# A change to a kernel

A Trainium2 kernel in raw Bass. Each change is traced through the code before it is run; then its result is given, and at the end why.

## The inputs

From the reference program:

~~~python
D_MODEL = 1024
BATCH = 1
SEQ = 256
DEPTH = 1
DEC_BATCH = 1
DEC_SEQ = 512
PAST_LEN = 128
RET_HEADS = 8
RET_DK = 64
RET_DV = 64
RET_WIDTH = RET_HEADS * RET_DV
RET_CHUNK = 128
ROPE_BASE = 10000.0
HG_HEADS = 4
HG_DK = 128
HG_DV = 128
HG_KDIM = HG_HEADS * HG_DK
HG_WIDTH = HG_HEADS * HG_DV
HG_CHUNK = 64
HG_SUB = 8
D_FF = 2816
CONV_W = 3
EPS = 1e-6
IN_SPLITS = (RET_HEADS * RET_DK, RET_HEADS * RET_DK, RET_WIDTH, RET_WIDTH,
             HG_KDIM, HG_KDIM, HG_KDIM, HG_WIDTH, HG_WIDTH, D_MODEL, D_MODEL)
D_IN = 2 * RET_HEADS * RET_DK + 2 * RET_WIDTH + 3 * HG_KDIM + 2 * HG_WIDTH + 2 * D_MODEL
F32 = jnp.float32
kernel_name = "hybrid_retention_hgrn2_convffn_encoder"
_drawn_inputs = setup_inputs
def setup_inputs(seed: int = 0) -> dict:
    key = jax.random.key(seed)
    ks = jax.random.split(key, 16)
    def dense(k, shape, fan_in):
        return jax.random.normal(k, shape, F32) * fan_in ** -0.5
    def gain(k, shape):
        return 1.0 + 0.02 * jax.random.normal(k, shape, F32)
    return {
        "x_prompt": jax.random.normal(ks[0], (BATCH, SEQ, D_MODEL), F32),
        "x_sample": jax.random.normal(ks[1], (DEC_BATCH, DEC_SEQ, D_MODEL), F32),
        "w_in": dense(ks[2], (DEPTH, D_MODEL, D_IN), D_MODEL),
        "lower_bounds": 0.1 * jax.random.normal(ks[3], (DEPTH + 1, 2, HG_KDIM), F32),
        "w_ret_norm": gain(ks[4], (DEPTH, RET_WIDTH)),
        "w_hg_norm": gain(ks[5], (DEPTH, HG_WIDTH)),
        "w_ret_up": dense(ks[6], (DEPTH, RET_WIDTH, D_MODEL), RET_WIDTH),
        "w_hg_up": dense(ks[7], (DEPTH, HG_WIDTH, D_MODEL), HG_WIDTH),
        "w_out": dense(ks[8], (DEPTH, D_MODEL, D_MODEL), D_MODEL),
        "norm_mix": gain(ks[9], (DEPTH, D_MODEL)),
        "norm_ffn": gain(ks[10], (DEPTH, D_MODEL)),
        "w_ffn_in": dense(ks[11], (DEPTH, D_MODEL, 2 * D_FF), D_MODEL),
        "conv_w": dense(ks[12], (DEPTH, CONV_W, D_FF), CONV_W),
        "conv_b": 0.01 * jax.random.normal(ks[13], (DEPTH, D_FF), F32),
        "w_ffn_down": dense(ks[14], (DEPTH, D_FF, D_MODEL), D_FF),
        "norm_final": gain(ks[15], (D_MODEL,)),
    }
def setup_inputs(seed=0):
    import zlib
    import numpy as np
    out = dict(_drawn_inputs(seed))
    spreads = {}
    factors = {'lower_bounds': 8.0,
     'w_ret_norm': 28.754,
     'w_hg_norm': 27.09,
     'norm_mix': 3.305,
     'norm_ffn': 14.338,
     'conv_b': 39.736,
     'norm_final': 8.191}
    for name, (base, spread) in spreads.items():
        noise = np.random.default_rng([zlib.crc32(name.encode()), seed]).standard_normal(out[name].shape)
        drawn = base * np.exp(spread * noise) if base else spread * noise
        out[name] = jnp.asarray(drawn.astype(out[name].dtype))
    for name, factor in factors.items():
        out[name] = (out[name] * factor).astype(out[name].dtype)
    return out
~~~

## The kernel

This version passes the check below. Parts that the changes do not touch are left out, as marked.

~~~python
from contextlib import ExitStack
import numpy as np
import concourse.bass as bass
from concourse import mybir
ALU = mybir.AluOpType
ACT = mybir.ActivationFunctionType
F32 = mybir.dt.float32
F32R = mybir.dt.float32r
U32 = mybir.dt.uint32
P = 128
D = 1024
KD = D // P
NS, NP = 512, 256
T = NS + NP
NT = T // P
# ... lines 16 to 20 left out
NF = FF // P
# ... lines 22 to 103 left out
V_MIX, V_FFN, V_GATE, V_CONV, V_LB = 0, 8, 16, 24, 24 + 4 * NF
# ... lines 105 to 125 left out
def build(nc, x_s, x_p, units, pairs, vec, w_final, ident_d, masks_d, rot_d, strips_d, y_s, y_p):
    with ExitStack() as ctx:
# ... lines 128 to 138 left out
        hn, x_in, xn, y32, junk = region(
            ("hn", [P, 2, KD, T], F32R),
            ("x_in", [P, NT, D], F32), ("xn0", [P, 2, D], F32), ("y32_0", [P, 2, D], F32), ("junk0", [P, D], F32))
# ... lines 142 to 174 left out
        x_ld = [sem(f"x_loaded{t}") for t in range(NT)]
# ... lines 176 to 291 left out
        def _(sp):
# ... lines 293 to 298 left out
            for t in range(NT):
                sp.dma_start(x_in[:, t, :], xs[t] if t < 4 else xp[t - 4]).then_inc(x_ld[t], 16)
            def mixer_loads(hd):
                for u in range(U_MIX):
                    load(hd * U_MIX + u, u % 2)
                    if u == 5:
                        after(sp, rp, 12 * hd)
                        src = strips_d[hd] if isinstance(hd, int) else strips_d[at(hd), :, :].rearrange("a p n -> (a p) n")
                        sp.dma_start(strips[:].rearrange("p a n -> p (a n)"), src).then_inc(strip_ld, 16)
            mixer_loads(0)
            with sp.Fori(1, HEADS_H) as hd:
                mixer_loads(hd)
            with sp.Fori(U_HG // 2, (U_O0 + 4) // 2) as i:
                load(2 * i, 0)
                load(2 * i + 1, 1)
            sp.wait_ge(unit_done, U_O0)
            sp.dma_start(h[:, 0:4, :], x_s.rearrange("(t p) d -> p t d", p=P)).then_inc(h_ld, 16)
            sp.dma_start(h[:, 4:6, :], x_p.rearrange("(t p) d -> p t d", p=P)).then_inc(h_ld, 16)
            with sp.Fori((U_O0 + 4) // 2, U_D // 2) as i:
                load(2 * i, 0)
                load(2 * i + 1, 1)
            for j in SEQ[:-2] + [SEQ[-1], SEQ[-2]]:
                b, prior = raw_of(j), prior_of(j)
                if j == 0:
                    sp.wait_ge(lo_split, U_D)
                elif j == 1:
                    sp.wait_ge(w_done, 2 * NT)
                elif prior is None:
                    sp.wait_ge(fdone, ORD[NF - 1, A11] + 1)
                else:
                    sp.wait_ge(flo, max(ORD[prior, A12], ORD[prior, S1]) + 1)
                sp.dma_start(raws[b][:, 0, :], pairs[j, 0]).then_inc(pu_ld[b], 16)
                if prior is not None:
                    sp.wait_ge(flo, ORD[prior, S3] + 1)
                sp.dma_start(raws[b][:, 1, 0:PIECE], pairs[j, 1][:, 0:PIECE]).then_inc(pw_ld[b], 16)
                if j == 1:
                    sp.dma_start(seconds[b], pairs[j, 0][:, 0:PIECE]).then_inc(b11_ld, 16)
                    sp.dma_start(fourth, pairs[j, 0][:, PIECE:UNIT]).then_inc(b21_ld, 16)
                if prior is not None:
                    sp.wait_ge(flo, ORD[prior, S4] + 1)
                sp.dma_start(raws[b][:, 1, PIECE:UNIT], pairs[j, 1][:, PIECE:UNIT]).then_inc(pv_ld[b], 16)
            sp.wait_ge(fdone, ORD[NF - 1, S4] + 1)
            sp.dma_start(wfin[:], w_final).then_inc(fin_ld, 16)
            ys = y_s.rearrange("(t p) d -> t p d", p=P)
            yp = y_p.rearrange("(t p) d -> t p d", p=P)
            for t in range(NT):
                sp.wait_ge(out_rdy0, t + 1)
                sp.wait_ge(out_rdy, t + 1)
                sp.dma_start(ys[t] if t < 4 else yp[t - 4], hw[:, t, :]).then_inc(out_st, 16)
            sp.wait_ge(out_st, 16 * NT)
        @blk.scalar
        def _(act):
            act.dma_start(vecs[:], vec).then_inc(vec_ld, 16)
            act.dma_start(ident[:], ident_d).then_inc(vec_ld, 16)
            def split_hi(n, slot):
                after(act, raw_ld[slot % 2], 8 * (n - slot % 2) + 16)
                after(act, unit_done, n - 3)
                act.activation(ring[:, 2 * slot:2 * slot + 2, 0, :], pieces(raw[:, slot % 2, :]), ACT.Copy).then_inc(hi_split, 1)
            def square(src, t, base, out):
                act.drain()
                act.activation(out, src, ACT.Square, accum_out=stat[:, 0, t:t + 1]).then_inc(sq_done, 1)
            def sqrt(t, base):
                act.wait_ge(var_done, base + t + 1)
                act.activation(stat[:, 2, t:t + 1], stat[:, 1, t:t + 1], ACT.Sqrt).then_inc(sd_done, 1)
            def norm_hi(t, base, y):
                act.wait_ge(y_done, base + t + 1)
                act.activation(hn[:, 0, :, t * P:(t + 1) * P], y[:, t % 2, :].rearrange("p (k n) -> p k n", k=KD),
# ... lines 366 to 381 stand in the diff
            act.dma_start(masks[:], masks_d).then_inc(mix_ld, 16)
            act.wait_ge(lb_max, 1)
            act.activation(lbt[:, 0:2, :], lb[:], ACT.Exp).then_inc(lb_exp, 1)
            def dense(u):
                return ps[:, 2 * (u % 2):2 * (u % 2) + 2, :].rearrange("p b n -> p (b n)")[:, 0:T]
            def pair(j):
                return ps[:, 4 + 2 * (j % 2):6 + 2 * (j % 2), :].rearrange("p b n -> p (b n)")
            def sigmoid(n, i, u):
                act.wait_ge(unit_done, n + 1)
                after(act, sc, i - 2)
                ins = act.activation(sig[:, u % 2, :], dense(u), ACT.Sigmoid)
                ins.then_inc(sg, 1)
                return ins
            def free_dense(u):
                act.drain().then_inc(dfree[u % 2], 1)
            def copy_y(hd, level):
                i = level.bit_length() - 1
                act.wait_ge(k_up, 9 * hd + 1 + i)
                act.wait_ge(mj, jobs_done(hd, "diag" if i == 0 else LEVELS[i - 1]))
                act.activation(strided(yc[:], 0, [[2 * level, T // (2 * level)], [level, 2], [1, level]]),
                               facing(tree_k[:], level, 0, T), ACT.Copy).then_inc(yc_done, 1)
            def swap(hd, u, i):
                act.wait_ge(unit_done, U_MIX * hd + u + 1)
                after(act, rot_done, 2 * hd + i)
                for q in range(4):
                    to = (q ^ 1) * 32
                    ins = act.activation(swp[to:to + 32, :], dense(u)[q * 32:q * 32 + 32, :], ACT.Copy)
                ins.then_inc(swap_done, 1)
            def turn_v(hd, u, job_before):
                act.wait_ge(unit_done, U_MIX * hd + u + 1)
                after(act, mj, job_before)
                act.activation(vT[:], dense(u), ACT.Copy).then_inc(vt_done, 1)
                free_dense(u)
            def move(hd, job):
                act.wait_ge(mj, jobs_done(hd, job))
                src = pair(JOBS.index(job))
                if job == "hgT":
                    act.activation(hv[:], src[:, 0:T], ACT.Copy).then_inc(mv, 1)
                elif job == "rvT":
                    act.activation(rv[:], src[:, 0:T], ACT.Copy).then_inc(mv, 1)
                elif job == "hgPV":
                    act.activation(otok[:, 0, :], src[:, 0:T], ACT.Copy).then_inc(mv, 1)
                elif job == "hoT":
                    tile = hd + HEADS_H - 1
                    dst, src, w = (oT[:, tile, :], src[:, 0:T], vecs[:, V_GATE + tile:V_GATE + tile + 1]) if isinstance(hd, int) else (
                        oT[:, at(tile), :], src[:, None, 0:T], vecs[:, bass.ds(V_GATE + tile, 1)])
                    act.activation(dst, src, ACT.Copy, scale=w).then_inc(mv, 1)
                elif job == 128:
                    for off, m in ((P, 0), (NS, 1)):
                        act.activation(strided(pt[:], off, [[2 * NS + 2 * P, 2], [1, P]]),
                                       strided(src, m * P, [[2 * P, 2], [1, P]]), ACT.Copy)
                    act.activation(pt[:, 4 * NS + P:4 * NS + 3 * P], src[:, NS:NS + 2 * P], ACT.Copy).then_inc(mv, 1)
                else:
                    act.activation(strided(pt[:], 2 * P, [[NS, 2], [1, 2 * P]]),
                                   strided(src, 0, [[2 * P, 2], [1, 2 * P]]), ACT.Copy)
                    act.activation(strided(pt[:], 2 * NS, [[NS, 2], [1, 2 * P]]),
                                   strided(src, 4 * P, [[2 * P, 2], [1, 2 * P]]), ACT.Copy).then_inc(mv, 1)
            def ret_hi(hd):
                act.wait_ge(rot_done, 2 * hd + 2)
                after(act, rpv, 12 * hd)
                for a in range(2):
                    own = slice(64 * a, 64 * a + 64)
                    for to in (0, 64):
                        act.activation(kdup[to:to + 64, a, :], kT[own, :], ACT.Copy)
                    ins = act.activation(qsplit[own, a, :], qT[own, :], ACT.Copy)
# ... lines 447 to 455 left out
            def mixer(hd, first):
# ... lines 457 to 459 left out
                split_hi(n + 2, 2)
                sigmoid(n, 4 * hd + 1, 0)
                free_dense(0)
                split_hi(n + 3, 3)
                sigmoid(n + 1, 4 * hd + 2, 1)
                free_dense(1)
                split_hi(n + 4, 0)
# ... lines 467 to 470 left out
                split_hi(n + 5, 1)
# ... lines 472 to 476 left out
                split_hi(n + 6, 2)
# ... lines 478 to 481 left out
                split_hi(n + 7, 3)
# ... lines 483 to 486 left out
                split_hi(n + 8, 0)
# ... lines 488 to 491 left out
                split_hi(n + 9, 1)
# ... lines 493 to 498 left out
            split_hi(U_HG + 2, 2)
            sigmoid(U_HG, 17, 0)
            split_hi(U_HG + 3, 3)
            sigmoid(U_HG + 1, 18, 1)
            split_hi(U_HG + 4, 0)
# ... lines 504 to 506 left out
            split_hi(U_HG + 5, 1)
# ... lines 508 to 516 left out
            with act.Fori(0, 2) as i2:
                for jj in range(4):
                    n = U_UP + 12 * i2 + 3 * jj
                    j = 4 * i2 + jj
                    split_hi(n + 2, (3 * jj + 2) % 4)
                    sigmoid(n, 20 + 2 * j + 1, 0)
                    free_dense(0)
                    split_hi(n + 3, (3 * jj + 3) % 4)
                    sigmoid(n + 1, 20 + 2 * j + 2, 1)
                    free_dense(1)
                    split_hi(n + 4, (3 * jj + 4) % 4)
                    act.wait_ge(m32, j + 1)
                    act.activation(merged[:, 0, at(j), :], tg[:, None, 0, :], ACT.Copy).then_inc(mhi, 1)
            for n in range(U_O0, U_O1):
                split_hi(n + 2, (n + 2) % 4)
            split_hi(U_O1 + 2, 2)
            split_hi(U_O1 + 3, 3)
# ... lines 534 to 589 left out
            def centre(i):
# ... lines 591 to 599 left out
                act.activation(cb[:, HALF:T], bank, ACT.Identity, bias=b, scale=w)
                act.activation(cb[:, 0:HALF], u2[:, i % 2, 0:HALF], ACT.Identity, bias=b, scale=w).then_inc(c_done, 1)
# ... lines 602 to 667 left out
                if hi == NF:
                    hi_upto(PLACE[down_pair(qs[-1]), A11] + 6)
                    gelu(hi - 1)
                    gate_hi(NF - 1)
                for n, x in enumerate(DOWN[d]):
                    hi_upto(PLACE[down_pair(qs[-1]), x] + 6)
                    if n == 1 and hi < NF:
                        gelu(hi - 1)
                    if n == 2 and hi < NF:
                        gate_hi(hi - 1)
                    if hi == NF and n == 2:
                        act.wait_ge(fdone, ORD[NF - 1, S4] + 1)
                        for t in range(3):
                            act.wait_ge(h_up, down_base(d) + 3 + t + 1)
                            squares(t, early(t), stat[:, 4, t:t + 1]).then_inc(half_sq, 1)
            base, order = down_base(len(STAGES) - 1), DOWN[-1]
            for t in range(3):
                act.wait_ge(h_up, base + 3 * order.index(S4) + t + 1)
                squares(t, late(t), stat[:, 0, t:t + 1]).then_inc(sq_done, 1)
            act.wait_ge(var_done, 2 * NT + 1)
            act.activation(stat[:, 2, 0:3], stat[:, 1, 0:3], ACT.Sqrt).then_inc(sd_done, 1)
            act.wait_ge(root_done, 1)
            act.wait_ge(weighed, 3)
            for t in range(3):
                act.activation(hw[:, t, early(t)], hw[:, t, early(t)], ACT.Copy, scale=stat[:, 3, t:t + 1]).then_inc(out_rdy0, 1)
            for t in range(3, NT):
                act.wait_ge(h_up, base + 3 * order.index(S3) + t - 3 + 1)
                squares(t, early(t), stat[:, 4, t:t + 1]).then_inc(half_sq, 1)
            for t in range(3, NT):
                act.wait_ge(h_up, base + 18 + t - 3 + 1)
                squares(t, late(t), stat[:, 0, t:t + 1]).then_inc(sq_done, 1)
                act.wait_ge(var_done, 2 * NT + 1 + t - 3 + 1)
                act.activation(stat[:, 2, t:t + 1], stat[:, 1, t:t + 1], ACT.Sqrt).then_inc(sd_done, 1)
                act.wait_ge(root_done, 1 + t - 3 + 1)
                act.wait_ge(weighed, 6 + t - 3 + 1)
                act.activation(hw[:, t, early(t)], hw[:, t, early(t)], ACT.Copy, scale=stat[:, 3, t:t + 1]).then_inc(out_rdy0, 1)
        @blk.vector
        def _(dve):
            def split_lo(n, slot):
                after(dve, hi_split, n + 1)
                dve.tensor_tensor(ring[:, 2 * slot:2 * slot + 2, 1, :], pieces(raw[:, slot % 2, :]),
                                  ring[:, 2 * slot:2 * slot + 2, 0, :].bitcast(F32), ALU.subtract).then_inc(lo_split, 1)
            def variance(t, base):
                dve.wait_ge(sq_done, base + t + 1)
                dve.tensor_scalar(stat[:, 1, t:t + 1], stat[:, 0, t:t + 1], 1.0 / D, EPS, ALU.mult,
                                  ALU.add).then_inc(var_done, 1)
            def scale(src, t, base, out):
                dve.wait_ge(sd_done, base + t + 1)
                dve.reciprocal(stat[:, 3, t:t + 1], stat[:, 2, t:t + 1])
                dve.drain()
                if t >= 2:
                    dve.wait_ge(tr_done, base + t - 1)
                dve.tensor_scalar(out[:, t % 2, :], src, stat[:, 3, t:t + 1], None, ALU.mult).then_inc(xn_done, 1)
            def weigh(t, base, col, bank, y):
                dve.wait_ge(tr_done, base + t + 1)
                y = y[:, t % 2, :].rearrange("p (k n) -> p k n", k=KD)
                dve.tensor_tensor(y,
                                  ps[:, bank:bank + 2, :].rearrange("p b (k n) -> p (b k) n", n=P),
                                  vecs[:, col:col + KD, None].broadcast_to([P, KD, P]), ALU.mult).then_inc(y_done, 1)
            def norm_low(t, base, y):
                dve.wait_ge(yhi_done, base + t + 1)
                y = y[:, t % 2, :].rearrange("p (k n) -> p k n", k=KD)
                dve.tensor_tensor(hn[:, 1, :, t * P:(t + 1) * P], y,
                                  hn[:, 0, :, t * P:(t + 1) * P].bitcast(F32), ALU.subtract).then_inc(ylo_done, 1)
                dve.drain()
# ... lines 733 to 750 stand in the diff
            dve.tensor_tensor(lb[:], lrow, lbt[:, 2:3, :].broadcast_to([P, 2, 8]), ALU.subtract).then_inc(lb_max, 1)
            dve.wait_ge(lb_exp, 1)
            dve.tensor_tensor(lbt[:, 2, :], lbt[:, 0, :], lbt[:, 1, :], ALU.add)
            dve.drain()
            dve.reciprocal(lbt[:, 1, :], lbt[:, 2, :])
            dve.drain()
            dve.tensor_tensor(lb[:, 0, :], lbt[:, 0, :], lbt[:, 1, :], ALU.mult)
            dve.drain()
            dve.tensor_scalar(lb[:, 1, :], lb[:, 0, :], -1.0, 1.0, ALU.mult, ALU.add)
            dve.drain()
            def dense(u):
                return ps[:, 2 * (u % 2):2 * (u % 2) + 2, :].rearrange("p b n -> p (b n)")[:, 0:T]
            def pair(j):
                return ps[:, 4 + 2 * (j % 2):6 + 2 * (j % 2), :].rearrange("p b n -> p (b n)")
            def decay(pr, i):
                a, m = divmod(i, 6)
                dve.wait_ge(rs, 12 * pr + i + 1)
                if i >= 4:
                    dve.wait_ge(rpv, 12 * pr + i - 3)
                width = NS if m < 4 else NP
                c0 = STRIP - NS - P * (m % 4)
                dve.tensor_tensor(pt[:, (i % 4) * NS:(i % 4) * NS + width], ps[:, 4 + i % 2, 0:width],
                                  strips[:, a, c0:c0 + width], ALU.mult).then_inc(rp, 1)
            def ret_gate(i, u):
                dve.wait_ge(sg, i)
                dve.tensor_tensor(rgate[:], dense(u), sig[:, u % 2, :], ALU.mult).then_inc(sc, 1)
                dve.drain().then_inc(dfree[u % 2], 1)
            def hg_gate(hd, u):
                dve.wait_ge(sg, 17 + hd)
                dve.tensor_tensor(sig[:, u % 2, :], dense(u), sig[:, u % 2, :], ALU.mult)
                dve.drain().then_inc(dfree[u % 2], 1)
                dve.wait_ge(mv, moved_to(hd + 1, "hoT"))
                dve.tensor_tensor(oT[:, HEADS_H + hd, :], oT[:, HEADS_H + hd, :], sig[:, u % 2, :], ALU.mult).then_inc(sc, 1)
            groups = ((otok[:, 0, :].rearrange("p (c e) -> p c e", e=P), osq[:, 0, :].rearrange("p (c e) -> p c e", e=P), 0, NT, P),
                      (otok[:, 1, :].rearrange("p (c e) -> p c e", e=DK_R), osq[:, 1, :].rearrange("p (c e) -> p c e", e=DK_R), NT, 3 * NT, DK_R))
            def head_squares(pr):
                dve.wait_ge(sqh, pr + 1)
                for _, square, c0, c1, _ in groups:
                    dve.tensor_reduce(hstat[:, 2, c0:c1], square, mybir.AxisListType.X, ALU.add)
                dve.drain()
                for _, _, c0, c1, width in groups:
                    ins = dve.tensor_scalar(hstat[:, 0, c0:c1], hstat[:, 2, c0:c1], 1.0 / width, EPS, ALU.mult, ALU.add)
                ins.then_inc(veps, 1)
            def head_norm(pr):
                dve.wait_ge(sdh, pr + 1)
                dve.reciprocal(hstat[:, 2, :], hstat[:, 1, :])
                dve.drain()
                for out, _, c0, c1, width in groups:
                    dve.tensor_tensor(out, out, hstat[:, 2, c0:c1, None].broadcast_to([P, c1 - c0, width]),
                                      ALU.mult).then_inc(normed, 1)
            def ret_finish(hd):
                dve.wait_ge(mj, jobs_done(hd, "roT"))
                pr = hd - 1
                if isinstance(hd, int):
                    dve.scalar_tensor_tensor(out=oT[:, pr, :], in0=pair(1)[:, 0:T], scalar=vecs[:, V_GATE + pr:V_GATE + hd],
                                             in1=rgate[:], op0=ALU.mult, op1=ALU.mult).then_inc(mg, 1)
                else:
                    dve.scalar_tensor_tensor(out=oT[:, at(pr), :], in0=pair(1)[:, None, 0:T],
                                             scalar=vecs[:, bass.ds(V_GATE + pr, 1)], in1=rgate[:, None, :],
                                             op0=ALU.mult, op1=ALU.mult).then_inc(mg, 1)
                dve.drain()
            def forget(hd, d):
                c = 4 * d + hd
                cols = (lb[:, 1, c:c + 1], lb[:, 0, c:c + 1]) if isinstance(c, int) else (lb[:, 1, at(c)], lb[:, 0, at(c)])
                dve.wait_ge(sg, 4 * hd + 1 + d)
# ... lines 816 to 877 left out
            def mixer(hd, first):
# ... lines 879 to 881 left out
                split_lo(n + 2, 2)
# ... lines 883 to 891 left out
                split_lo(n + 3, 3)
# ... lines 893 to 896 left out
                split_lo(n + 4, 0)
# ... lines 898 to 903 left out
                split_lo(n + 5, 1)
# ... lines 905 to 910 left out
                split_lo(n + 6, 2)
# ... lines 912 to 919 left out
                split_lo(n + 7, 3)
# ... lines 921 to 926 left out
                split_lo(n + 8, 0)
                merge(hd, 64)
                update(hd, 128)
                split_lo(n + 9, 1)
# ... lines 931 to 935 left out
            split_lo(U_HG + 2, 2)
# ... lines 937 to 943 left out
            split_lo(U_HG + 3, 3)
# ... lines 945 to 947 left out
            split_lo(U_HG + 4, 0)
# ... lines 949 to 951 left out
            split_lo(U_HG + 5, 1)
# ... lines 953 to 960 left out
            with dve.Fori(0, 2) as i2:
                for jj in range(4):
                    n = U_UP + 12 * i2 + 3 * jj
                    j = 4 * i2 + jj
                    split_lo(n + 2, (3 * jj + 2) % 4)
                    split_lo(n + 3, (3 * jj + 3) % 4)
                    split_lo(n + 4, (3 * jj + 4) % 4)
# ... lines 968 to 982 left out
            for n in range(U_O0, U_O1):
                split_lo(n + 2, (n + 2) % 4)
            split_lo(U_O1 + 2, 2)
# ... lines 986 to 989 left out
            split_lo(U_O1 + 3, 3)
# ... lines 991 to 1186 left out
                        dve.scalar_tensor_tensor(out=stat[:, 1, 0:3], in0=stat[:, 0, 0:3], scalar=1.0 / D, in1=stat[:, 5, 0:3],
                                                 op0=ALU.mult, op1=ALU.add).then_inc(var_done, 1)
                        dve.wait_ge(sd_done, 2 * NT + 1)
                        dve.reciprocal(stat[:, 3, 0:3], stat[:, 2, 0:3]).then_inc(root_done, 1)
                        dve.wait_ge(root_done, 1)
                        for t in range(3):
                            dve.tensor_scalar(hw[:, t, late(t)], hw[:, t, late(t)], stat[:, 3, t:t + 1], None, ALU.mult).then_inc(out_rdy, 1)
                    elif x == S3:
                        dve.drain()
                        for t in range(3, NT):
                            dve.tensor_tensor(hw[:, t, early(t)], h[:, t, early(t)], wfin[:, early(t)], ALU.mult).then_inc(weighed, 1)
                        dve.wait_ge(half_sq, NT)
                        dve.tensor_scalar(stat[:, 5, 3:NT], stat[:, 4, 3:NT], 1.0 / D, EPS, ALU.mult, ALU.add).then_inc(half_var, 1)
            for t in range(3, NT):
                down_sums(d, hi, qs, A22, (t - 3,))
                dve.drain()
                dve.tensor_tensor(hw[:, t, late(t)], h[:, t, late(t)], wfin[:, late(t)], ALU.mult).then_inc(weighed, 1)
                dve.wait_ge(sq_done, 2 * NT + t + 1)
                dve.wait_ge(half_var, 2)
                dve.tensor_scalar(stat[:, 1, t:t + 1], stat[:, 0, t:t + 1], 1.0 / D, stat[:, 5, t:t + 1], ALU.mult,
                                  ALU.add).then_inc(var_done, 1)
                dve.wait_ge(sd_done, 2 * NT + 1 + t - 3 + 1)
                dve.reciprocal(stat[:, 3, t:t + 1], stat[:, 2, t:t + 1]).then_inc(root_done, 1)
                dve.wait_ge(root_done, 1 + t - 3 + 1)
                dve.tensor_scalar(hw[:, t, late(t)], hw[:, t, late(t)], stat[:, 3, t:t + 1], None, ALU.mult).then_inc(out_rdy, 1)
        @blk.gpsimd
        def _(pool):
            def blocks(t):
                return t.rearrange("p (a n) -> p a n", a=HK)
            r = raws[raw_of(0)]
            b11, b21, b12, b22 = (blocks(r[:, a, b * PIECE:b * PIECE + PIECE]) for a in range(2) for b in range(2))
            pool.wait_ge(mlo, KD)
            pool.wait_ge(pu_ld[raw_of(0)], 16)
            pool.wait_ge(pw_ld[raw_of(0)], 16)
            pool.wait_ge(pv_ld[raw_of(0)], 16)
            pool.tensor_tensor(FIRST[S1], b12, b11, ALU.add).then_inc(first_sum, 1)
            pool.wait_ge(first_sum, 1)
            pool.tensor_tensor(FIRST[S2], b22, FIRST[S1], ALU.add).then_inc(first_sum, 1)
            pool.tensor_tensor(b12, b22, b12, ALU.add).then_inc(first_sum, 1)
            pool.wait_ge(first_sum, 2)
            pool.tensor_tensor(FIRST[A22], b21, FIRST[S2], ALU.add).then_inc(first_sum, 1)
            pool.wait_ge(y_done, NT + 2)
            for x in SUMS:
                combine_tokens(pool, 0, x, s_done, 0)
            sum_weights(pool, 1, S3)
            sum_weights(pool, 1, S1)
            b = raw_of(1)
            pool.wait_ge(b11_ld, 16)
            pool.wait_ge(t_sum[S3][b], 16)
            pool.dma_start(seconds[b], raws[b][:, 1, 0:PIECE], accum_op=ALU.add).then_inc(second_sum, 16)
            pool.wait_ge(b21_ld, 16)
            pool.wait_ge(second_sum, 16)
            pool.dma_start(fourth, seconds[b], accum_op=ALU.add).then_inc(t_sum[A22][b], 16)
            for j, x in SUMMED:
                if j > 1:
                    sum_weights(pool, j, x)
        @blk.tensor
        def _(pe):
            def transposes(src, bank, t, base):
                pe.wait_ge(xn_done, base + t + 1)
                for k in range(KD):
                    ins = pe.transpose(ps[:, bank + k // 4, (k % 4) * P:(k % 4 + 1) * P],
                                       src[:, t % 2, k * P:(k + 1) * P], ident[:])
                ins.then_inc(tr_done, 1)
            pe.wait_ge(vec_ld, 32)
            def first_transposes(t):
# ... lines 1253 to 1259 stand in the diff
                    w = ring[:, piece, a, w0:w1]
                    x = m[:, b, mt, cols[0]:cols[1]]
                    ins = pe.matmul(out, w if stationary_w else x, x if stationary_w else w,
                                    start=start and i == 0, stop=stop and i == 2)
                return ins
            def part(n, slot, bank, i):
                if i == 0:
                    pe.wait_ge(lo_split, n + 1)
                (c0, w), ks = (GROUPS[0], range(2 * i, 2 * i + 2)) if i < 4 else (GROUPS[1], range(4 * (i - 4), 4 * (i - 4) + 4))
                for k in ks:
                    ins = passes(ps[:, bank + (i >= 4), 0:w], 2 * slot + k // HK, k % HK * P, k % HK * P + P, hn, k, (c0, c0 + w),
                                 k == 0, k == KD - 1)
                if i == 5:
                    ins.then_inc(unit_done, 1)
            def banks(j):
                return 4 + 2 * (j % 2)
            def score(pr, i):
                a, m = divmod(i, 6)
                c0, w = GROUPS[m // 4]
                if i >= 2:
                    pe.wait_ge(rp, 12 * pr + i - 1)
                pe.matmul(ps[:, 4 + i % 2, 0:w], kdup[:, a, m * P:(m + 1) * P], qsplit[:, a, c0:c0 + w],
                          start=True, stop=False)
                pe.matmul(ps[:, 4 + i % 2, 0:w], klow[:, a, m * P:(m + 1) * P], qsplit[:, a, c0:c0 + w],
                          start=False, stop=True).then_inc(rs, 1)
            def values(pr, i):
                a, m = divmod(i, 6)
                c0, w = GROUPS[m // 4]
                pe.wait_ge(rp, 12 * pr + i + 1)
                for c in range(w // P):
                    col = c * P + 64 * a
                    ins = pe.matmul(ps[:, 6 + m // 4, col:col + 64], pt[:, (i % 4) * NS + c * P:(i % 4) * NS + (c + 1) * P],
                                    rv[:, m * P + 64 * a:m * P + 64 * a + 64], start=a == 0 and m in (0, 4) and c == 0,
                                    stop=m in (3, 5), skip_group_check=True)
                ins.then_inc(rpv, 1)
            def retention_start(pr):
                pe.wait_ge(kq_lo, pr + 1)
                pe.wait_ge(mv, moved_to(pr, "rvT"))
                score(pr, 0)
                score(pr, 1)
            def retention_part(pr, i):
                values(pr, i)
                if i + 2 < 12:
                    score(pr, i + 2)
            def job(hd, what, first=False):
                j = JOBS.index(what)
                b = banks(j)
                if j == 0:
                    pe.wait_ge(rp, 12 * hd)
                elif j == 1:
                    pe.wait_ge(ro, hd)
                elif first and j < 4:
                    pe.wait_ge(y_done, NT)
                elif JOBS[j - 2] in MERGED:
                    pe.wait_ge(mg, merged_to(hd, JOBS[j - 2]))
                else:
                    pe.wait_ge(mv, moved_to(hd, JOBS[j - 2]))
                out = lambda c0, w: psf[:, b * 512 + c0:b * 512 + c0 + w]
                tok = lambda c: (c * P, (c + 1) * P)
                if what == "diag":
                    pe.wait_ge(qk_done, hd + 1)
                    for c in range(NT):
                        ins = pe.matmul(out(c * P, P), yc[:, c * P:(c + 1) * P], qh[:, c * P:(c + 1) * P], start=True, stop=True)
                elif what in ("hoT", "roT"):
                    x = ("hoT", "roT").index(what)
                    pe.wait_ge(normed, 2 * hd - 1 + x)
                    for c in range(NT):
                        ins = pe.transpose(out(c * P, P), otok[:, x, c * P:(c + 1) * P], ident[:])
                elif what in ("hgT", "rvT"):
                    pe.wait_ge(vt_done, 2 * hd + (1 if what == "hgT" else 2))
                    for c in range(NT):
                        ins = pe.transpose(out(c * P, P), vT[:, c * P:(c + 1) * P], ident[:])
                elif what == "hgPV":
                    pe.wait_ge(mg, merged_to(hd, 64))
                    pe.wait_ge(mv, moved_to(hd, 256))
                    for c in range(NT):
                        keys = range(4) if c < 4 else range(4, 6)
                        for m in keys:
                            s0 = m * NS + c * P if m < 4 else 4 * NS + (m - 4) * NP + (c - 4) * P
                            ins = pe.matmul(out(c * P, P), pt[:, s0:s0 + P], hv[:, m * P:(m + 1) * P],
                                            start=m == keys[0], stop=m == keys[-1])
                elif what < 128:
                    i = what.bit_length() - 1
                    pe.wait_ge(yc_done, 7 * hd + i + 1)
                    pe.wait_ge(q_up, 9 * hd + 1 + i)
                    for c in range(NT):
                        ins = pe.matmul(out(c * P, P), yc[:, c * P:(c + 1) * P], facing(tree_q[:], what, c * P, P),
                                        start=True, stop=True)
                else:
                    i = what.bit_length() - 1
                    pe.wait_ge(q_up, 9 * hd + 1 + i)
                    pe.wait_ge(k_up, 9 * hd + 1 + i)
                    cb_ = what // P
                    for m in range(NT if what == 128 else 4):
                        right = (m // cb_) % 2
                        q0 = (m // (2 * cb_)) * 2 * what + (0 if right else what)
                        ins = pe.matmul(out(m * what, what), tree_k[:, right, m * P:(m + 1) * P],
                                        tree_q[:, 1 - right, q0:q0 + what], start=True, stop=True)
                ins.then_inc(mj, 1)
            WHEN = {(3, 5): "diag", (4, 1): 1, (4, 3): 2, (4, 5): 4, (5, 0): "hgT", (5, 2): 8,
                    (5, 4): 16, (6, 0): 32, (6, 2): 64, (6, 5): 128, (7, 1): 256, (7, 3): "hgPV", (7, 5): "rvT"}
            def mixer_part(hd, first, u, i):
                k = 6 * u + i
                if not first and k == 1:
                    retention_start(hd - 1)
                if not first and 2 <= k < 14:
                    retention_part(hd - 1, k - 2)
                if not first and (u, i) == (3, 2):
                    job(hd, "hoT")
                    job(hd, "roT")
                if u > 3 or (u, i) == (3, 5):
                    if (u, i) in WHEN:
                        job(hd, WHEN[u, i], first)
            def first_units():
                for c in range(NT // 2):
                    for u in range(2):
                        if c == 0:
                            pe.wait_ge(lo_split, u + 1)
                        if u == 0:
                            pe.wait_ge(ylo_done, 2 * c + 2)
                        c0 = 2 * c * P
                        bank = 2 * u + c // 2
                        for k in range(KD):
                            ins = passes(ps[:, bank, c0 % NS:c0 % NS + 2 * P], 2 * u + k // HK, k % HK * P, k % HK * P + P, hn, k,
# ... lines 1384 to 1391 stand in the diff
                for u in range(2 if first else 0, U_MIX):
                    after(pe, dfree[u % 2], 4 * hd + u // 2)
                    for i in range(6):
                        part(U_MIX * hd + u, u % 4, 2 * (u % 2), i)
                        mixer_part(hd, first, u, i)
            mixer(0, True)
            with pe.Fori(1, HEADS_H) as hd:
                mixer(hd, False)
            for u in range(HEADS_H):
                pe.wait_ge(dfree[u % 2], 16 + u // 2)
                for i in range(6):
                    part(U_HG + u, u, 2 * (u % 2), i)
                    if (u, i) != (3, 5):
                        mixer_part(HEADS_H, False, u, i)
            with pe.Fori(0, 2) as i2:
                for jj in range(4):
                    n = U_UP + 12 * i2 + 3 * jj
                    j = 4 * i2 + jj
                    for u in range(2):
                        pe.wait_ge(dfree[u], 18 + j)
                        for i in range(6):
                            part(n + u, (3 * jj + u) % 4, 2 * u, i)
                    pe.wait_ge(lo_split, n + 3)
                    pe.wait_ge(glo, KD)
                    pe.wait_ge(upf, j + 1)
                    for kind in range(2):
                        for b, (c0, w) in enumerate(GROUPS):
                            for k in range(4 * kind, 4 * kind + 4):
                                ins = passes(ps[:, 4 + 2 * kind + b, 0:w], 2 * ((3 * jj + 2) % 4) + k // HK, k % HK * P,
                                             k % HK * P + P, gated, k, (c0, c0 + w), k % 4 == 0, k % 4 == 3)
                    ins.then_inc(unit_done, 1)
            def rows(n, k2, m, mt, t, bank, start, stop):
                return passes(ps[:, bank, :], 2 * n % 8 + k2, 0, PIECE, m, mt, (t * P, (t + 1) * P), start, stop, stationary_w=False)
            pe.wait_ge(dfree[0], 26)
            pe.wait_ge(dfree[1], 26)
            for k in range(KD):
                n = U_O0 + k // 2
                if k % 2 == 0:
                    pe.wait_ge(lo_split, n + 1)
                pe.wait_ge(mlo, k + 1)
                for t in range(NT):
                    if k == 0 and t == 4:
                        pe.wait_ge(upf, KD + 1)
                    ins = rows(n, k % 2, merged, k, t, t, k == 0, k == KD - 1)
                    if k == KD - 1:
                        ins.then_inc(w_done, 1)
                if k == KD - 1:
                    pe.drain().then_inc(unit_done, 1)
                elif k % 2 == 1:
                    ins.then_inc(unit_done, 1)
            def second_transposes(o):
                if o > 0:
                    pe.wait_ge(y_done, NT + o)
                transposes(hxn, 4, o, NT)
            for o, t in enumerate(TILES2):
                if o >= 2:
                    pe.wait_ge(h_up, o - 1)
                for k in range(KD):
                    n = U_O1 + k // 2
                    if o == 0 and k % 2 == 0:
                        pe.wait_ge(lo_split, n + 1)
                    ins = rows(n, k % 2, merged, k, t, (6 + o) % 8, k == 0, k == KD - 1)
                    if o == NT - 1 and k % 2 == 1 and k < KD - 1:
                        ins.then_inc(unit_done, 1)
                ins.then_inc(w_done, 1)
# ... lines 1457 to 1616 left out
~~~

## The check

Each version is built for the chip and then run in the instruction-level simulator with its race detector on. The run must end, and the outputs must be finite and agree with the reference within bounds. A version can fail by a data race, a semaphore race, a deadlock, NaN or inf, wrong values, a read of memory that it has not written, or a refusal by the build. The simulator fills memory that was never written with NaN and refuses most reads of bytes that still belong to an earlier tile.

## Change 1, to the kernel above

~~~diff
--- before.py
+++ after.py
@@ -366,16 +366,25 @@
                                ACT.Copy).then_inc(yhi_done, 1)
             act.wait_ge(seeded, 1)
             act.activation(hstat[:, 1, 0:1], hstat[:, 0, 0:1], ACT.Sqrt)
-            for t in range(-3, NT):
-                if t + 3 < NT:
-                    act.wait_ge(x_ld[t + 3], 16)
-                    square(x_in[:, t + 3, :], t + 3, 0, junk[:])
-                if 0 <= t + 2 < NT:
-                    sqrt(t + 2, 0)
-                if t >= 0:
-                    norm_hi(t, 0, y32)
-                if t in (0, 1):
-                    split_hi(t, t)
+            def first_square(t):
+                act.wait_ge(x_ld[t], 16)
+                square(x_in[:, t, :], t, 0, junk[:])
+            first_square(0)
+            for t in range(3):
+                first_square(t + 1)
+                sqrt(t, 0)
+            first_square(4)
+            norm_hi(0, 0, y32)
+            sqrt(3, 0)
+            split_hi(0, 0)
+            norm_hi(1, 0, y32)
+            split_hi(1, 1)
+            first_square(5)
+            sqrt(4, 0)
+            norm_hi(2, 0, y32)
+            sqrt(5, 0)
+            for t in range(3, NT):
+                norm_hi(t, 0, y32)
             act.wait_ge(yhi_done, NT)
             act.wait_ge(ylo_done, NT)
             act.dma_start(rot[:], rot_d).then_inc(mix_ld, 16)
@@ -733,18 +742,33 @@
             dve.memset(hstat[:, 0, 0:1], 1.0).then_inc(seeded, 1)
             for a in range(2):
                 dve.memset(klow[64 - 64 * a:128 - 64 * a, a, :].bitcast(F32), 0.0)
+            def first_scale(t):
+                scale(x_in[:, t, :], t, 0, xn)
+            def first_weigh(t):
+                weigh(t, 0, V_MIX, 4 + 2 * (t % 2), y32)
+            variance(0, 0)
+            for t in range(2):
+                variance(t + 1, 0)
+                first_scale(t)
             dve.wait_ge(vec_ld, 32)
-            for t in range(-2, NT + 1):
-                if t + 2 < NT:
-                    variance(t + 2, 0)
-                if 0 <= t + 1 < NT:
-                    scale(x_in[:, t + 1, :], t + 1, 0, xn)
-                if 0 <= t < NT:
-                    weigh(t, 0, V_MIX, 4 + 2 * (t % 2), y32)
-                if t > 0:
-                    norm_low(t - 1, 0, y32)
-                if t in (1, 2):
-                    split_lo(t - 1, t - 1)
+            first_weigh(0)
+            variance(3, 0)
+            first_scale(2)
+            first_weigh(1)
+            norm_low(0, 0, y32)
+            split_lo(0, 0)
+            norm_low(1, 0, y32)
+            split_lo(1, 1)
+            first_scale(3)
+            first_weigh(2)
+            norm_low(2, 0, y32)
+            for t in (4, 5):
+                variance(t, 0)
+                first_scale(t)
+                first_weigh(t - 1)
+                norm_low(t - 1, 0, y32)
+            first_weigh(5)
+            norm_low(5, 0, y32)
             lrow = vecs[:, V_LB:V_LB + 16].rearrange("p (r c) -> p r c", r=2)
             dve.tensor_tensor(lbt[:, 2, :], lrow[:, 0, :], lrow[:, 1, :], ALU.max)
             dve.drain()
@@ -1253,7 +1277,7 @@
                 if t >= 2:
                     pe.wait_ge(y_done, t - 1)
                 transposes(xn, 4 + 2 * (t % 2), t, 0)
-            for t in range(4):
+            for t in range(3):
                 first_transposes(t)
             def passes(out, piece, w0, w1, m, mt, cols, start, stop, stationary_w=True):
                 for i, (a, b) in enumerate(((0, 0), (0, 1), (1, 0))):
@@ -1384,8 +1408,8 @@
                                          (c0, c0 + 2 * P), k == 0, k == KD - 1)
                         if c == NT // 2 - 1:
                             ins.then_inc(unit_done, 1)
-                        if c == 0:
-                            first_transposes(4 + u)
+                        if c == 0 or (c, u) == (1, 0):
+                            first_transposes(3 + 2 * c + u)
             def mixer(hd, first):
                 if first:
                     first_units()
~~~

### Trace

1. Hunks, in order.
- ScalarE start-up: the rolled loop becomes a hand-ordered list of `first_square`, `sqrt`, `norm_hi` and `split_hi`. It touches `x_in`, `junk`, `stat` columns 0 and 2, `hn[:, 0]`, `ring` slots 0 and 1, and `x_ld`, `sq_done`, `var_done`, `sd_done`, `y_done`, `yhi_done`, `hi_split`.
- VectorE start-up: the same for `variance`, `scale`, `weigh`, `norm_low` and `split_lo`. It touches `stat` 1 and 3, `xn`, `y32`, `hn[:, 1]`, reads of PSUM banks 4 to 7, and `var_done`, `xn_done`, `y_done`, `ylo_done`, `lo_split`. The `vec_ld` wait moves.
- TensorE: three transposes up front instead of four.
- `first_units`: the remaining transposes come at (c,u) = (0,0), (0,1), (1,0), for tiles 3, 4, 5.

2. The new ScalarE order, unrolled: sq0; sq1, sqrt0; sq2, sqrt1; sq3, sqrt2; sq4; hi0; sqrt3; split_hi0; hi1; split_hi1; sq5; sqrt4; hi2; sqrt5; hi3; hi4; hi5. All six squares, roots and highs appear once, in tile order, so counts by tile number remain meaningful. `square` begins with `act.drain()`, so each rewrite of `junk` follows completion of the earlier work on that engine.

3. The new VectorE order, unrolled: var0; var1, scale0; var2, scale1; `vec_ld` wait; weigh0; var3; scale2; weigh1; low0; split_lo0; low1; split_lo1; scale3; weigh2; low2; [var4, scale4, weigh3, low3]; [var5, scale5, weigh4, low4]; weigh5; low5. The first use of `vecs` is in weigh0, behind `dve.wait_ge(vec_ld, 32)`. Moving that wait exposes no earlier read.

4. First trips by hand.
- sq0 gives `sq_done` 1, var0 gives `var_done` 1. sqrt0 waits `var_done` >= 1 and gives `sd_done` 1. scale0 waits 1 and gives `xn_done` 1.
- sqrt1 waits 2 (var1 comes ahead of scale0), and sqrt2 waits 3 (var2 comes ahead of scale1). Both are reached.
- PE transposes 0 and 1 run on `xn_done` 1 and 2, giving `tr_done` 2. weigh0 waits `tr_done` 1 and gives `y_done` 1.
- hi0 waits `y_done` 1 and gives `yhi_done` 1.

5. Middle trips. sqrt3 waits `var_done` >= 4; var3 comes directly after weigh0 and needs only `sq_done` 4, which sq3 supplied. scale2 waits `sd_done` 3 (sqrt2) and `tr_done` 1. Transpose 2 waits `y_done` 1 and `xn_done` 3, giving `tr_done` 3. weigh1 gives `y_done` 2. low0 waits `yhi_done` 1; split_lo0 waits `hi_split` 1, and split_hi0 stands after sqrt3, already reachable. low1 waits `yhi_done` 2, from hi1, which needs `y_done` 2. split_lo1 waits `hi_split` 2. scale3 waits `sd_done` 4 (sqrt3) and `tr_done` 2. weigh2 waits `tr_done` 3 and gives `y_done` 3. Everything up to there progresses.

6. Do VectorE and ScalarE agree on what follows? VectorE stands at low2: `dve.wait_ge(yhi_done, base + t + 1)`, that is `yhi_done` >= 3. The third increment comes from `norm_hi(2, 0, y32)`. ScalarE, after split_hi1 and `first_square(5)`, meets `sqrt(4, 0)` before that, and its line is `act.wait_ge(var_done, base + t + 1)`, that is `var_done` >= 5.

7. Who brings `var_done` to 5? The increments issued so far are var0, var1, var2 and var3: 4. The fifth is `variance(4, 0)`, whose first appearance is in `for t in (4, 5):`, after `norm_low(2, 0, y32)`. So ScalarE at sqrt4 waits for var4, behind low2; VectorE at low2 waits for hi2, behind sqrt4. This is a cycle of two engines. A wait holds back everything behind it in its own engine's stream, so neither passes.

8. Could another engine supply the missing increments? The printed `var_done` increments are VectorE's, in `variance` and at the end of the kernel; the printed `yhi_done` increment is in `norm_hi` on ScalarE. The counts are per tile from base 0, and the old loop relied on that same count. In the old order at t = 2, VectorE ran var4, scale3, weigh2, low1 while ScalarE ran sq5, sqrt4, hi2: var4 preceded anything that needed hi2. The new order moved var4 behind low2 but left sqrt4 ahead of hi2. The cycle does not depend on timing.

9. A second instance, were the first absent: sqrt5 precedes hi3 and waits `var_done` 6, while var5 stands after low3, which waits `yhi_done` 4 from hi3. It is the same shape again.

10. TensorE at that point. c=0,u=0 waits `lo_split` 1 and `ylo_done` 2, both given by low0, low1 and split_lo0. Transposes 3 wait `y_done` 2 and `xn_done` 4, given by weigh1 and scale3. c=0,u=1 waits `lo_split` 2, given. Transposes 4 wait `xn_done` 5 from scale4, which is behind low2, so TensorE stalls as well. Tile indices 3+2c+u give 3, 4, 5: none is missed or repeated.

11. Could a race be reported before the hang? `first_units` writes bank `2 * u + c // 2`, within 0 to 3, while transposes use 4 to 7. Transposes 3 into banks 6 and 7 wait `y_done` 2, so weigh1 has finished reading them. The Trainium skill's PSUM page makes same-bank access by two engines an error, and that wait rules it out here.

12. `y32` reuse: weigh2 overwrites half 0 after low0, whose wait `yhi_done` 1 covers ScalarE's read and whose trailing `dve.drain()` covers its own. `xn` reuse: scale2 and scale3 wait `tr_done` 1 and 2. The `hn` columns read by c=0 are tiles 0 and 1, behind `ylo_done` 2; low2 would write other columns. No race is found in the prefix that runs.

13. No new operand, dtype or buffer size appears, so no build rule on operands comes into play. Sequences for tiles 4 and 5 on TensorE and VectorE alone would close (transposes 5 need `xn_done` 6 and `y_done` 4), but they are never reached.

14. Weighing: the sqrt4/low2 cycle is certain on every schedule and comes before any output is stored. The sqrt5/low3 cycle ranks second. The forecast is a deadlock in the start-up normalisation, with ScalarE at `var_done` >= 5, VectorE at `yhi_done` >= 3 and TensorE at `xn_done` >= 5.

Verdict before the run: it deadlocks (chance of passing: 2 in 100).

### Result

The version deadlocked.

~~~text
DeadlockException: Deadlock detected!
simulate(): machine quiescent with 47 timeline(s) still parked — deadlock:
  core 0 I-2530: parked on SemWait { wait: SyncWait { sync_type: semaphore, id: 125, ant_name: Some("yhi_done"), wait_mode: sem_ge_imm, wait_value: Some(3), wait_reg: None }, receive_overhead_ns: 7 }
  core 0 I-463: parked on SemWait { wait: SyncWait { sync_type: semaphore, id: 120, ant_name: Some("var_done"), wait_mode: sem_ge_imm, wait_value: Some(5), wait_reg: None }, receive_overhead_ns: 8 }
  core 0 I-4980: parked on SemWait { wait: SyncWait { sync_type: semaphore, id: 157, ant_name: Some("merged_lo"), wait_mode: sem_ge_imm, wait_value: Some(8), wait_reg: None }, receive_overhead_ns: 8 }
  core 0 I-5349: parked on SemWait { wait: SyncWait { sync_type: semaphore, id: 122, ant_name: Some("xn_done"), wait_mode: sem_ge_imm, wait_value: Some(5), wait_reg: None }, receive_overhead_ns: 29 }
[cut]
~~~

## Trying a fix

Steps 6 and 7 found this: `yhi_done` 3 is VectorE's wait at low2, `var_done` 5 ScalarE's at `sqrt(4, 0)`, `xn_done` 5 TensorE's. Each of sqrt4 and sqrt5 must follow the high that admits its variance; step 9's pair is mended too. The message is cut.

~~~diff
--- before.py
+++ after.py
@@ -381,8 +381,8 @@
             split_hi(1, 1)
             first_square(5)
-            sqrt(4, 0)
-            norm_hi(2, 0, y32)
-            sqrt(5, 0)
-            for t in range(3, NT):
+            for t in (2, 3):
+                norm_hi(t, 0, y32)
+                sqrt(t + 2, 0)
+            for t in range(4, NT):
                 norm_hi(t, 0, y32)
             act.wait_ge(yhi_done, NT)
~~~

The chain becomes hi2, low2, var4, sqrt4, scale4, weigh3, hi3, low3, var5, sqrt5, scale5, weigh4. TensorE gives `tr_done` 4 and 5 before its wait for `ylo_done` 4, and 6 after it, in time for weigh5. Counts and buffers stay the same; `xn`, `y32` and banks 4 to 7 keep their guarding waits. The remaining risk is a hazard in a left-out line that the hang hid, which seems small. Chance of passing: 93 in 100.

The patched version passed the check.

The run confirms that the hang is gone and the check passes; the patched version was not run on a chip. The patch cures both cycles and keeps VectorE's and TensorE's new orders. It gives up `sqrt(4, 0)` ahead of `norm_hi(2, 0, y32)`, and likewise for tile 5. The cause's "must follow" holds only with VectorE's list as it stands: by the code, `variance(4, 0)` before `norm_low(2, 0, y32)` and `variance(5, 0)` before that of tile 3 would serve too, untried.

## Why change 1 failed

Two in-order streams must not each put the increment that the other awaits behind their own wait. The old loops kept this: they had the same `sqrt` before the same `norm_hi`, but `variance(t + 2, 0)` ran before `norm_low` of tile t, which came one trip later. The Trainium skill's PSUM page calls ScalarE's and VectorE's queues strict FIFO. A chip would hang too: the skill's page on debugging hangs names an unsatisfiable set of semaphore waits as a cause.

The trace in hindsight. The forecast was right. Steps 6 and 7 decided it, and the message also bears out step 10's wait of TensorE. The result settles that the start-up prefix reaches those waits. Step 9's second cycle was not reached in the failing run; the patched version lacks it, with `sqrt` of tile 5 after `norm_hi` of tile 3. Step 5's "already reachable" for `split_hi(0, 0)` leaned on the left-out body of `after`; that VectorE parked at low2 shows it got past `split_lo(1, 1)`.

To carry over. When rolled loops on two engines are replaced by hand-ordered calls, list both streams and check, for each semaphore wait, that its producer does not stand behind a wait which the first engine satisfies only later in its own stream.
